# A change to a kernel

A Trainium2 kernel in Tile. Each change is traced through the code before it is run; then its result is given, and at the end why.

## The inputs

From the reference program:

~~~python
D_MODEL = 1024
BATCH = 1
SEQ = 1024
DEPTH = 1
DEC_BATCH = 1
DEC_SEQ = 256
PAST_LEN = 128
DN_HEADS = 4
DN_DK = 128
DN_DV = 128
DN_QK = DN_HEADS * DN_DK
DN_V = DN_HEADS * DN_DV
DN_CHUNK = 64
CONV_K = 5
DN_CONV_CH = 2 * DN_QK + DN_V
SG_GROUPS = 4
SG_GROUP_DIM = 128
SG_WIDTH = SG_GROUPS * SG_GROUP_DIM
SG_CHUNK = 128
N_MEM = 256
XA_HEADS = 4
XA_HEAD_DIM = D_MODEL // XA_HEADS
D_FF = ((8 * D_MODEL + 3 * 256 - 1) // (3 * 256)) * 256
N_IN = DN_CONV_CH + 4 * DN_HEADS + DN_V + 2 * SG_WIDTH + 2 * D_MODEL
EPS = 1e-6
kernel_name = 'hybrid_deltanet_gmlp_memxattn_encoder'
_drawn_inputs = setup_inputs
def setup_inputs(seed: int = 0) -> dict:
    key = jax.random.key(seed)
    ks = iter(jax.random.split(key, 48))
    f32 = jnp.float32
    nrm = lambda shape, fan: jax.random.normal(next(ks), shape, f32) * (fan ** -0.5)
    gain = lambda shape: 1.0 + 0.02 * jax.random.normal(next(ks), shape, f32)
    small = lambda shape: 0.02 * jax.random.normal(next(ks), shape, f32)
    nl = DEPTH
    a_log = jnp.log(jax.random.uniform(next(ks), (nl, 2, DN_HEADS), f32, 1.0, 16.0))
    dt = jnp.exp(jax.random.uniform(next(ks), (nl, 2, DN_HEADS), f32, np.log(1e-3), np.log(1e-1)))
    dt_bias = dt + jnp.log(-jnp.expm1(-dt))
    return {
        'x_prompt': jax.random.normal(next(ks), (BATCH, SEQ, D_MODEL), f32),
        'x_sample': jax.random.normal(next(ks), (DEC_BATCH, DEC_SEQ, D_MODEL), f32),
        'mem_prompt': jax.random.normal(next(ks), (BATCH, N_MEM, D_MODEL), f32),
        'mem_sample': jax.random.normal(next(ks), (DEC_BATCH, N_MEM, D_MODEL), f32),
        'norm_mix_w': gain((nl, D_MODEL)),
        'w_in': nrm((nl, D_MODEL, N_IN), D_MODEL),
        'conv_w': nrm((nl, CONV_K, DN_CONV_CH), CONV_K),
        'dn_a_log': a_log,
        'dn_dt_bias': dt_bias,
        'dn_norm_w': gain((nl, DN_DV)),
        'w_up_a': nrm((nl, DN_V, D_MODEL), DN_V),
        'sg_ln_w': gain((nl, SG_WIDTH)),
        'sg_ln_b': small((nl, SG_WIDTH)),
        'sg_w': nrm((nl, SG_GROUPS, SG_CHUNK, SG_CHUNK), SG_CHUNK),
        'sg_b': small((nl, SG_GROUPS, SG_CHUNK)),
        'w_up_b': nrm((nl, SG_WIDTH, D_MODEL), SG_WIDTH),
        'w_out': nrm((nl, D_MODEL, D_MODEL), D_MODEL),
        'norm_xa_w': gain((nl, D_MODEL)),
        'norm_mem_w': gain((nl, D_MODEL)),
        'xa_w_q': nrm((nl, D_MODEL, D_MODEL), D_MODEL),
        'xa_w_kv': nrm((nl, D_MODEL, 2 * D_MODEL), D_MODEL),
        'xa_w_o': nrm((nl, D_MODEL, D_MODEL), D_MODEL),
        'norm_ffn_w': gain((nl, D_MODEL)),
        'ffn_w_gate_up': nrm((nl, D_MODEL, 2 * D_FF), D_MODEL),
        'ffn_w_down': nrm((nl, D_FF, D_MODEL), D_FF),
        'final_norm_w': gain((D_MODEL,)),
    }
def setup_inputs(seed=0):
    import zlib
    import numpy as np
    out = dict(_drawn_inputs(seed))
    spreads = {}
    factors = {'norm_mix_w': 3.59,
     'dn_norm_w': 7.843,
     'sg_ln_w': 7.599,
     'sg_ln_b': 8.0,
     'sg_b': 8.0,
     'norm_xa_w': 8.0,
     'norm_mem_w': 8.0,
     'norm_ffn_w': 15.284,
     'final_norm_w': 7.883}
    for name, (base, spread) in spreads.items():
        noise = np.random.default_rng([zlib.crc32(name.encode()), seed]).standard_normal(out[name].shape)
        drawn = base * np.exp(spread * noise) if base else spread * noise
        out[name] = __import__('jax').numpy.asarray(drawn.astype(out[name].dtype))
    for name, factor in factors.items():
        out[name] = (out[name] * factor).astype(out[name].dtype)
    return out
~~~

## The kernel

This version passes the check below. Parts that the changes do not touch are left out, as marked.

~~~python
import math
from contextlib import ExitStack
import concourse.bass as bass
import concourse.tile as tile
from concourse import mybir
from concourse._compat import with_exitstack
F32 = mybir.dt.float32
F32R = mybir.dt.float32r
I32 = mybir.dt.int32
AF = mybir.ActivationFunctionType
ALU = mybir.AluOpType
AX = mybir.AxisListType
PSUM = bass.MemoryType.PSUM
DRAM = bass.MemoryType.DRAM
P = 128
D = 1024
KT = D // P
NP, NS = 1024, 256
NTOK = NP + NS
NCH = NTOK // P
NMEM = 256
HEADS = 4
NFF = 2816 // P
EPS = 1e-6
BLOCKS = ((0, 512), (512, 512), (1024, 256))
PAIRS = NFF // 2
GELU_C = 0.044715
GELU_S = math.sqrt(2.0 / math.pi)
C_ID, C_TRI, C_NEG, C_M64, C_M128, C_BD, C_ONE = 0, 128, 384, 640, 768, 896, 900
N_CONST = 901
S_MIX, S_XA, S_MEM, S_FFN, S_FIN, S_CONV, S_DNW, S_LNW, S_LNB = 0, 8, 16, 24, 32, 40, 100, 101, 105
N_SMALL = 109
def f32(ap):
    return ap.bitcast(F32)
# ... lines 35 to 39 left out
class Trunk:
    def __init__(self, ctx, tc, a):
# ... lines 42 to 45 left out
        self.order, self.taken, self.split_done, self.loaded = [], 0, 0, 0
        self.raws, self.tiles = {}, {}
# ... lines 48 to 58 left out
    def main(self, gen):
        for _ in gen:
            self.pump()
    def side(self, gen):
        s = Side(gen, self.clock)
        self.sides.append(s)
        return s
    def finish(self, *which):
        while any(s in self.sides for s in which):
            self.clock = max(self.clock, min(s.at for s in self.sides))
            self.pump()
    def until(self, s, ready):
        while not ready():
            self.clock = max(self.clock, s.at)
            self.pump()
    def mm(self, out, l, r, start=True, stop=True, more=False):
        n = 1
        for x in out.shape[1:]:
            n *= x
        if l.dtype == F32R:
            self.clock += max(n, 16) / 2.4 * (1 if n >= 256 else 4)
        else:
            self.clock += (4 * n / 2.4) if n > 1 else 2
        self.nc.tensor.matmul(out, l, r, start=start, stop=stop, skip_group_check=more)
    def mm3(self, ps, pairs, start=True, stop=True, more=False):
        last = len(pairs) - 1
        for i, (wh, wl, xh, xl) in enumerate(pairs):
            self.mm(ps, wh, xh, start and i == 0, False, more)
            self.mm(ps, wh, xl, False, False, more)
            self.mm(ps, wl, xh, False, stop and i == last, more)
            yield 0
    def tr(self, out, x, ident):
        self.clock += 64
        self.nc.tensor.transpose(out, x, ident)
    def split(self, hi, lo, src, eng=None):
        self.nc.scalar.activation(hi, src, AF.Copy)
        (eng or self.nc.vector).tensor_tensor(out=lo, in0=src, in1=f32(hi), op=ALU.subtract)
    def raw(self):
        return self.wp.tile([P, 1056], F32, tag="raw", name="raw")
    def load(self, i):
        while self.loaded <= i and self.loaded < len(self.order):
            src = self.order[self.loaded][0]
            raw = self.raw()[:, :1024]
            self.nc.sync.dma_start(raw, src)
            self.raws[self.loaded] = raw
            self.loaded += 1
    def split_w(self, i):
        while self.split_done <= i and self.split_done < len(self.order):
            j = self.split_done
            self.load(j)
            key = self.order[j][1]
            p = getattr(self, key)
            hi = p.tile([P, 1024], F32R, tag="whi", name="whi")
            lo = p.tile([P, 1024], F32R, tag="wlo", name="wlo")
            self.split(hi, lo, self.raws.pop(j), self.nc.vector if self.lo_vector else self.nc.gpsimd)
            self.tiles[j] = (hi, lo)
            self.split_done += 1
    def take(self):
        i = self.taken
        self.taken += 1
        self.split_w(i)
        self.load(i + 1)
        return self.tiles.pop(i)
    def ahead(self):
        self.split_w(self.taken)
        self.load(self.taken + 1)
@with_exitstack
def trunk_kernel(ctx: ExitStack, tc: tile.TileContext, a):
    nc = tc.nc
    V, S, G, T, SY = nc.vector, nc.scalar, nc.gpsimd, nc.tensor, nc.sync
    K = Trunk(ctx, tc, a)
    mm, mm3, tr, split = K.mm, K.mm3, K.tr, K.split
    def pool(name, bufs=1, **kw):
        if kw.get("space") != DRAM:
            kw["reuse_waits"] = "tile"
        return tc.tile_pool(name=name, bufs=bufs, **kw)
    cp = ctx.enter_context(pool("const"))
    wp = K.wp = ctx.enter_context(pool("w", 2))
    hp = ctx.enter_context(pool("h"))
    pm = ctx.enter_context(pool("pm", 4, space=PSUM))
    pq = ctx.enter_context(pool("pq", 4, space=PSUM))
    dp = ctx.enter_context(pool("dram", space=DRAM))
    ctx.enter_context(tc.manual_schedule(engines={nc.tensor.engine}))
    fills = [16, 17, 18, 19] + list(range(16))
    plan = []
    n = 0
    for h in range(HEADS):
        for kind in range(3):
            plan.append(("conv", kind, h))
# ... lines 148 to 154 stand in the diff
        elif job[0] == "gate":
            order.append((a["w_g"][job[1]], "wp"))
    order += [(a["w_k"][m], "wp") for m in range(KT)]
    order += [(a["w_v"][h, i], "wp") for h in range(HEADS) for i in range(2)]
    order += [(a["w_ub"][m], "wp") for m in range(KT // 2)]
    order += [(a["w_ua"][m], "wp") for m in range(KT // 2)]
    order += [(a["w_out"][m], "wp" if m < 2 else "wx") for m in range(KT)]
    order += [(a["w_q"][m], "wp") for m in range(KT)]
    order += [(a["w_o"][m], "wp" if m < 2 else "wx") for m in range(KT)]
    K.order = order
    cst = cp.tile([P, N_CONST], F32, name="cst")
    sm = cp.tile([P, N_SMALL], F32, name="sm")
    ident = cst[:, C_ID : C_ID + P]
# ... lines 168 to 171 left out
    one = cst[:, C_ONE : C_ONE + 1]
    def bank(p=pq, tag="b"):
        return p.tile([P, 512], F32, tag=tag, name="bank")
    def wk(w, k, m=P):
        return w[0][:, k * m : (k + 1) * m], w[1][:, k * m : (k + 1) * m]
    def rsqrt(y, x, scratch):
        V.tensor_scalar(out=y.bitcast(I32), in0=x.bitcast(I32), scalar1=-0.5, scalar2=float(0x5F3759DF), op0=ALU.mult, op1=ALU.add)
        for _ in range(3):
            V.scalar_tensor_tensor(out=scratch, in0=y, scalar=-0.5, in1=x, op0=ALU.mult, op1=ALU.mult)
            V.tensor_tensor(out=scratch, in0=scratch, in1=y, op=ALU.mult)
            V.scalar_tensor_tensor(out=y, in0=scratch, scalar=1.5, in1=y, op0=ALU.add, op1=ALU.mult)
    class Norm:
        def __init__(self, p, n):
            self.p, self.n = p, n
            self.acc = p.tile([P, 512], F32, tag="nacc", name="nacc", bufs=2)[:, :n]
            self.k = 0
        def add(self, x, eng=None):
            if self.k == 0:
                S.activation(self.acc, x, AF.Square)
            else:
                sq = self.p.tile([P, 512], F32, tag="nsq", name="nsq", bufs=3)[:, : self.n]
                S.activation(sq, x, AF.Square)
                (eng or V).tensor_tensor(out=self.acc, in0=self.acc, in1=sq, op=ALU.add)
            self.k += 1
        def rest(self, xk, wcol, sink, pace=1300, shared=(), lag=1500, ks=range(KT), inplace=False, ready=None, halves=1, lag2=2800):
            p, n = self.p, self.n
            nb = n // P
            yield lag
            pc = bank()
            for c in range(nb):
                for i in range(halves):
                    mm(pc[:, c : c + 1], self.acc[:, i * n + c * P : i * n + (c + 1) * P], one, i == 0, i == halves - 1)
            y = p.tile([P, 4], F32, tag="nst", name="nst", bufs=2)[:, :nb]
            ms, sc = pc[:, 4 : 4 + nb], pc[:, 8 : 8 + nb]
            V.tensor_scalar(out=ms, in0=pc[:, :nb], scalar1=1.0 / D, scalar2=EPS, op0=ALU.mult, op1=ALU.add)
            rsqrt(y, ms, sc)
            yield lag2
            pb = bank()
            for c in range(nb):
                mm(pb[:, c * P : (c + 1) * P], y[:, c : c + 1].to_broadcast([P, P]), ident)
            while ready is not None and not ready():
                yield 300
            if shared:
                rb = self.acc
                S.activation(rb, pb[:, :n], AF.Copy)
            for k in ks:
                if k in shared:
                    S.activation(xk(k), xk(k), AF.Copy, scale=sm[:, wcol + k : wcol + k + 1])
                    G.tensor_tensor(out=xk(k), in0=xk(k), in1=rb, op=ALU.mult)
                    sink(k, xk(k))
                    continue
                t = xk(k) if shared or inplace else p.tile([P, 512], F32, tag="nsq", name="nt", bufs=3)[:, :n]
                V.scalar_tensor_tensor(out=t, in0=xk(k), scalar=sm[:, wcol + k : wcol + k + 1], in1=pb[:, :n], op0=ALU.mult, op1=ALU.mult)
                sink(k, t)
                yield pace * n / 512
    def norm(p, xk, n, wcol, sink, pace=1300, step=700, lag=1500):
        nm = Norm(p, n)
        for k in range(KT):
            nm.add(xk(k))
            yield step
        yield from nm.rest(xk, wcol, sink, pace, lag=lag)
    def to_h(h, b):
        return lambda k, t: split(h[b][0][:, k, :], h[b][1][:, k, :], t, V if k % 2 else G)
    def act_tiles(p=None):
        p = p or hp
        return [
            (
                p.tile([P, KT, n], F32R, tag=f"hi{b}", name=f"hi{b}"),
                p.tile([P, KT, n], F32R, tag=f"lo{b}", name=f"lo{b}"),
            )
            for b, (_, n) in enumerate(BLOCKS)
        ]
    def proj(ps, w, h, b, ks=range(KT)):
        if (id(h), b) in K.pending:
            K.finish(K.pending.pop((id(h), b)))
        hi, lo = h[b]
        yield from mm3(ps, [(*wk(w, k), hi[:, k, :], lo[:, k, :]) for k in ks], ks[0] == 0, ks[-1] == KT - 1)
    def tile_of(h, evac):
        w = K.take()
        for b, (t0, n) in enumerate(BLOCKS):
            ps = bank(pm)[:, :n]
            yield from proj(ps, w, h, b)
            if b == 0:
                K.ahead()
# ... lines 256 to 259 left out
    ses = ExitStack()
    svp = ses.enter_context(pool("svw", 2))
    xp = ses.enter_context(pool("xin"))
    sv = []
    def x_load(src, t0, n, name):
        x = xp.tile([P, KT, 512], F32, tag="x", name=name)[:, :, :n]
        for k in range(0, KT, 2):
            SY.dma_start(x[:, k : k + 2, :], src[:, k : k + 2, t0 : t0 + n])
        return x
    def sv_raw(half):
        raws = [K.raw() for _ in range(2)]
# ... lines 271 to 314 stand in the diff
    gtd = dp.tile([16, P, NTOK], F32, name="gtd")
    tbd = dp.tile([KT, P, NTOK], F32, name="tbd")
    grd = dp.tile([2, 40, P], F32, name="grd")
    sqd = dp.tile([3, HEADS, P, NS], F32, name="sqd")
    beta = cp.tile([P, 2, 40], F32, name="beta")
    gcol = cp.tile([P, 2, 40], F32, name="gcol")
# ... lines 321 to 337 stand in the diff
    sw = sp.tile([P, 4, P], F32, name="sw")
# ... lines 339 to 345 stand in the diff
        V.tensor_scalar(out=mu[:, cs], in0=mu[:, cs], scalar1=1.0 / 512, scalar2=None, op0=ALU.mult)
# ... lines 347 to 353 stand in the diff
            V.tensor_scalar(out=vg[:, c, :], in0=vg[:, c, :], scalar1=mu[:, c : c + 1], scalar2=rs[:, c : c + 1], op0=ALU.subtract, op1=ALU.mult)
    lns = {}
    def decays():
        S.activation(rows[:, 0:8], rows[:, 0:8], AF.Exp)
        wk5 = sp.tile([P, 5, NCH, 8], F32, name="wk5")
        z, s_, q_, p_, r_ = (wk5[:, i] for i in range(5))
        gm = sp.tile([P, 2, 40], F32, name="gm")
        def cols(dst, d):
            return (
                (dst[:, d, 0:32].rearrange("p (h c) -> p c h", h=4), slice(0, 8)),
                (dst[:, d, 32:40].rearrange("p (h c) -> p c h", h=4), slice(8, 10)),
            )
        S.activation(z, ab[:, :, 0:8], AF.Tanh, scale=0.5)
        for d in range(2):
            for dst, cc in cols(beta, d):
                V.tensor_scalar(out=dst, in0=z[:, cc, 4 * d : 4 * d + 4], scalar1=0.5, scalar2=0.5, op0=ALU.mult, op1=ALU.add)
        V.tensor_tensor(out=r_, in0=ab[:, :, 8:16], in1=rows[:, 8:16].unsqueeze(1).to_broadcast([P, NCH, 8]), op=ALU.add)
        V.scalar_tensor_tensor(out=z, in0=r_, scalar=-1.0, in1=r_, op0=ALU.mult, op1=ALU.max)
        S.activation(z, z, AF.Exp, scale=-1.0)
        yield 1500
        V.tensor_scalar(out=s_, in0=z, scalar1=2.0, scalar2=None, op0=ALU.add)
        V.reciprocal(s_, s_)
        V.tensor_tensor(out=s_, in0=s_, in1=z, op=ALU.mult)
        V.tensor_tensor(out=q_, in0=s_, in1=s_, op=ALU.mult)
        V.tensor_scalar(out=p_, in0=q_, scalar1=1.0 / 17, scalar2=None, op0=ALU.mult)
        for j in (15, 13, 11, 9, 7, 5, 3):
            V.scalar_tensor_tensor(out=p_, in0=p_, scalar=1.0 / j, in1=q_, op0=ALU.add, op1=ALU.mult)
        V.scalar_tensor_tensor(out=p_, in0=p_, scalar=1.0, in1=s_, op0=ALU.add, op1=ALU.mult)
        V.tensor_scalar(out=r_, in0=r_, scalar1=0.0, scalar2=None, op0=ALU.max)
        V.scalar_tensor_tensor(out=p_, in0=p_, scalar=2.0, in1=r_, op0=ALU.mult, op1=ALU.add)
        for d in range(2):
            for dst, cc in cols(gm, d):
                n = cc.stop - cc.start
                V.scalar_tensor_tensor(
                    out=dst, in0=p_[:, cc, 4 * d : 4 * d + 4], scalar=-1.0,
                    in1=rows[:, 4 * d : 4 * d + 4].unsqueeze(1).to_broadcast([P, n, 4]), op0=ALU.mult, op1=ALU.mult)
        gr = sp.tile([40, 2, P], F32, name="gr")
        yield 9000
        pr = bank()
        for d in range(2):
            mm(pr[:40, d * P : (d + 1) * P], gm[:, d, :], tri[d])
        V.tensor_copy(gr, pr[:40, : 2 * P].rearrange("p (d t) -> p d t", d=2))
        SY.dma_start(grd.rearrange("d r t -> r d t"), gr)
        yield 1000
        pt = bank()
# ... lines 399 to 427 stand in the diff
        mm(pw, one.to_broadcast([P, P]), sw.rearrange("p g t -> p (g t)"))
        for g in range(4):
            V.scalar_tensor_tensor(out=bias2[:, g, :], in0=pw[:, g * P : (g + 1) * P], scalar=lnb05[:, g : g + 1], in1=bias2[:, g, :], op0=ALU.mult, op1=ALU.add)
    def mix(g, b, ug):
        t0, n = BLOCKS[b]
        while lns[b] in K.sides:
            yield 300
        yield MIX
        pmx = bank()
        for c in range(n // P):
            mm(pmx[:, c * P : (c + 1) * P], vg[:, t0 // P + c, g * P : (g + 1) * P], sw[:, g, :])
        mx = sp.tile([P, 512], F32, tag="gt", name="mx", bufs=3)[:, :n]
        V.scalar_tensor_tensor(
            out=quad(mx), in0=quad(pmx[:, :n]),
# ... lines 442 to 472 stand in the diff
    des = ExitStack()
    qp = des.enter_context(pool("dn"))
    mine = qp.tile([P, 4], F32, name="mine")
    for i, (x, y) in enumerate(((0, 2), (1, 3), (0, 1), (2, 3))):
        V.scalar_tensor_tensor(out=mine[:, i : i + 1], in0=bdm[:, x : x + 1], scalar=-1.0, in1=bdm[:, y : y + 1], op0=ALU.mult, op1=ALU.subtract)
    def gs():
        return qp.tile([P, 514], F32, tag="gs", name="gs", bufs=3)
    def conv_tile(kind, h, out):
        w = K.take()
        acc = qp.tile([P, NP], F32, tag=f"cv{kind}", name="acc", bufs=1 if kind == 2 else 2)
        wc = S_CONV + 5 * (kind * 4 + h)
        def conv(raw, dst, n):
            for j in range(5):
                wj = sm[:, wc + j : wc + j + 1]
                src = raw[:, j : j + n]
                if j == 0:
                    S.activation(dst, src, AF.Copy, scale=wj)
# ... lines 490 to 493 left out
            S.activation(t, dst, AF.Tanh, scale=0.5)
            yield CONV
            V.scalar_tensor_tensor(out=dst, in0=t, scalar=1.0, in1=dst, op0=ALU.add, op1=ALU.mult)
        def after():
            for b, n in ((0, 510), (1, 514)):
                while len(raws) <= b:
                    yield 300
                yield from conv(raws[b], acc[:, 510 * b : 510 * b + n], n)
            out.append(quad(acc))
            while len(raws) < 3:
                yield 300
            smp = gs()[:, :NS]
            yield from conv(raws[2], smp, NS)
            SY.dma_start(sqd[kind, h], smp)
        def new_raw(*zeros):
            raw = qp.tile([P, 518], F32, tag="craw", name="craw", bufs=3)
            for x in zeros:
                G.memset(raw[:, x : x + 2], 0.0)
            return raw
        raws = []
        K.side(after())
        for b, (t0, n) in enumerate(BLOCKS):
            ps = bank(pm)[:, :n]
            yield from proj(ps, w, x_h, b)
            if b == 0:
                K.ahead()
                first, second = new_raw(0), new_raw(516)
                S.activation(first[:, 2 : 2 + n], ps, AF.Copy)
                G.tensor_copy(second[:, 0:4], first[:, 510:514])
                raws.append(first)
            elif b == 1:
                S.activation(second[:, 4 : 4 + n], ps, AF.Copy)
                raws.append(second)
            else:
                raw = new_raw(0, 258)
                S.activation(raw[:, 2 : 2 + n], ps, AF.Copy)
                raws.append(raw)
# ... lines 531 to 533 left out
    def big(tag, bufs=1):
        return qp.tile([P, 8, P], F32, tag=tag, name=tag, bufs=bufs)
# ... lines 536 to 539 left out
    def dn_batch(bi, qkv, chains):
        cs = slice(8 * bi, 8 * bi + 8)
        cw = qp.tile([P, 20, 8], F32, tag="cw", name="cw", bufs=2)
# ... lines 543 to 548 left out
        for d in range(2):
            gb = big(f"gb{d}")
            SY.dma_start(gb, grd[d, cs, :].unsqueeze(0).to_broadcast([P, 8, P]))
            dec.append(gb)
        yield 2500
        for d in range(2):
            gb = dec[d]
            gc = gcol[:, d, cs]
# ... lines 557 to 560 left out
            V.tensor_tensor(out=bpe_, in0=gl, in1=gc, op=ALU.subtract)
            S.activation(bpe_, bpe_, AF.Exp)
            S.activation(eg_, gc, AF.Exp)
            for c in range(8):
                V.scalar_tensor_tensor(out=gb[:, c, :], in0=gb[:, c, :], scalar=gc[:, c : c + 1], in1=neg[d], op0=ALU.subtract, op1=ALU.add)
# ... lines 566 to 569 left out
            bp.append(bp_), bpe.append(bpe_), egl.append(egl_), eg.append(eg_), neg_eg.append(ne_)
        ssk, ssq, r, scr, r2, iv = (cw[:, i] for i in (0, 1, 2, 3, 6, 7))
        pg = [bank(pm), bank(pm)]
        for b in range(8):
            mm(pg[b // 4][:, (b % 4) * P : (b % 4 + 1) * P], k2[:, b, :], k2[:, b, :])
        junk = gs()[:, :P]
        for b in range(8):
            V.scalar_tensor_tensor(
                out=junk, in0=pg[b // 4][:, (b % 4) * P : (b % 4 + 1) * P], scalar=1.0, in1=ident, op0=ALU.mult, op1=ALU.mult,
# ... lines 579 to 581 left out
        V.tensor_scalar(out=scr, in0=ssk, scalar1=4.0 * EPS, scalar2=None, op0=ALU.add)
        rsqrt(r, scr, r2)
        V.tensor_tensor(out=r2, in0=r, in1=r, op=ALU.mult)
        V.scalar_tensor_tensor(out=iv, in0=r, scalar=0.5, in1=scr, op0=ALU.mult, op1=ALU.mult)
        for d in range(2):
            V.tensor_tensor(out=bp[d], in0=beta[:, d, cs], in1=r2, op=ALU.mult)
            V.tensor_tensor(out=bpe[d], in0=bpe[d], in1=bp[d], op=ALU.mult)
        aT = [big(f"aT{d}", 2) for d in range(2)]
        for hf in range(2):
            hs = slice(4 * hf, 4 * hf + 4)
            pa = bank()
            for c in range(4):
                mm(pa[:, c * P : (c + 1) * P], k2[:, 4 * hf + c, :], q2[:, 4 * hf + c, :])
# ... lines 595 to 606 left out
        for d in range(2):
            for s in range(4):
                q = slice(32 * s, 32 * s + 32)
# ... lines 610 to 620 left out
        for i in range(30, -1, -1):
# ... lines 622 to 624 left out
            V.tensor_tensor(
                out=t3, in0=u3[:, i:, c:].rearrange("p j c -> p c j"),
                in1=XL[:, 32 * i + i : 32 * i + 32].unsqueeze(1).to_broadcast([P, m, n]), op=ALU.mult)
# ... lines 628 to 654 left out
        pc = bank()
# ... lines 656 to 662 left out
        V.tensor_scalar(out=ssq, in0=pc[:, :8], scalar1=4.0 * EPS, scalar2=EPS * P, op0=ALU.add, op1=ALU.mult)
        V.tensor_tensor(out=X[0], in0=X[0], in1=X[1], op=ALU.add)
# ... lines 665 to 700 left out
        halves = [slice(4 * hf, 4 * hf + 4) for hf in range(2)]
# ... lines 702 to 746 left out
        for step in range(nsteps):
            last = step == nsteps - 1
            for grp in groups:
                ws = {}
# ... lines 751 to 802 left out
        sso, ms, t_ = cw[:, 4], cw[:, 5], cw[:, 19]
# ... lines 804 to 807 left out
        V.scalar_tensor_tensor(out=ms, in0=sso, scalar=1.0 / P, in1=ssq, op0=ALU.mult, op1=ALU.add)
        rsqrt(t_, ms, sso)
        yield ROOT[bi]
        V.tensor_tensor(out=o, in0=o, in1=t_.unsqueeze(2).to_broadcast([P, 8, P]), op=ALU.mult)
# ... lines 812 to 825 left out
        S.activation(t, ps, AF.Tanh, scale=0.5)
# ... lines 827 to 831 left out
    def gate_pair(i, j):
        ws = [K.take()]
# ... lines 834 to 845 left out
            t = qp.tile([P, NP], F32, tag=f"cv{kind}", name="acc", bufs=1 if kind == 2 else 2)
# ... lines 847 to 849 left out
    def sample():
# ... lines 851 to 871 left out
        raw = qp.tile([P, 518], F32, tag="craw", name="mraw", bufs=3)[:, :512]
# ... lines 873 to 876 left out
    mhi = hp.tile([P, KT, 512], F32R, tag="hi0", name="mhi")
    mlo = hp.tile([P, KT, 512], F32R, tag="lo0", name="mlo")
# ... lines 879 to 891 left out
    def load_yb():
        for b, (t0, n) in enumerate(BLOCKS):
            hi, lo = yb_h[b]
# ... lines 895 to 899 left out
    def mem_k(m):
        w = K.take()
        ps = bank(pm)
        for k in range(KT):
            wh, wl = wk(w, k)
# ... lines 905 to 913 left out
    def mem_v(h):
        pss = [bank(pm)[:, :256] for _ in range(4)]
        for i in range(2):
            w = K.take()
            for c in range(4):
                cs = slice(c * P, (c + 1) * P)
                for k in range(4):
                    wh, wl = wk(w, k, 256)
# ... lines 922 to 942 left out
    def up_b():
        gate_load()
        for j, (m, b) in enumerate(jobs):
# ... lines 946 to 949 left out
            hi, lo = yb_h[b]
# ... lines 951 to 958 left out
    def load_ya():
        des.close()
        up = K.up = ues.enter_context(pool("up"))
        for b, (t0, n) in enumerate(BLOCKS):
            hi, lo = (up.tile([P, 4, n], F32R, tag=f"{x}{b}", name=f"y{x}{b}") for x in ("hi", "lo"))
# ... lines 964 to 971 left out
        def finish(b, k, t):
            hi, lo = y_h[b]
            V.tensor_tensor(out=t[0], in0=t[0], in1=t[1], op=ALU.mult)
            split(hi[:, k : k + 2, :], lo[:, k : k + 2, :], t[0], V)
        todo = [(b, k) for b in range(3) for k in (0, 2)]
# ... lines 977 to 984 left out
    def rest():
        for m in range(1, KT):
            yield from mem_k(m)
        for h in range(HEADS):
            yield from mem_v(h)
        yield from up_b()
# ... lines 991 to 1006 left out
            ta, tb = (up.tile([P, 512], F32, tag=f"g{x}", name=f"g{x}", bufs=6)[:, :n] for x in "ab")
# ... lines 1008 to 1010 left out
    def up_a():
        for _ in range(3):
            merge_load()
        for j, (m, b) in enumerate(jobs):
# ... lines 1015 to 1018 left out
            hi, lo = y_h[b]
# ... lines 1020 to 1027 left out
    K.lo_vector = False
# ... lines 1029 to 1035 left out
        def parts(self, m, b, ks, ps=None):
# ... lines 1037 to 1046 left out
        def run(self, xsrc, scale, wcol, xpool, store, sinks=None, then=None, ready=None, after=None):
# ... lines 1048 to 1095 left out
    K.wx = wxs.enter_context(pool("wx", 6))
# ... lines 1097 to 1103 left out
    def attend(h, qh, ql, kh, kl, vh, vl, o_h):
        es = {}
        def scores(b, c):
# ... lines 1107 to 1111 left out
            for j in range(2):
                ms = slice(j * 512 + g * NMEM, j * 512 + (g + 1) * NMEM)
# ... lines 1114 to 1130 left out
        todo = [(b, c) for b, (_, n) in enumerate(BLOCKS) for c in range(0, n // P, 2)]
        yield some(todo)
        yield some(todo)
        for b, (t0, n) in enumerate(BLOCKS):
# ... lines 1135 to 1143 left out
            for j in range(2):
# ... lines 1145 to 1155 left out
                else:
                    hi, lo = o_h[b]
# ... lines 1158 to 1161 left out
    for h in range(HEADS):
# ... lines 1163 to 1183 left out
        if h == HEADS - 1:
            o_h = act_tiles()
            raws = []
# ... lines 1187 to 1195 left out
            for b in range(3):
                hi, lo = o_h[b]
                for i in range(3):
                    sl = slice(2 * i, 2 * i + 2)
# ... lines 1200 to 1214 left out
    def sinks(b, x, hs):
        hi, lo = hs[b]
# ... lines 1217 to 1228 left out
    def pair_of(p):
        return tuple(p.tile([P, 1024], F32R, tag=tag, name=tag, bufs=2) for tag in ("whi", "wlo"))
# ... lines 1231 to 1234 left out
    def gu_sa(f):
# ... lines 1236 to 1238 left out
        hi, lo = gu_w[f, 1] = pair_of(wp)
        s = sum_room()
        G.tensor_tensor(out=s[:, 512:], in0=u[:, :512], in1=u[:, 512:], op=ALU.add)
        G.tensor_tensor(out=s[:, :512], in0=s[:, 512:], in1=g[:, :512], op=ALU.add)
# ... lines 1243 to 1248 left out
        G.tensor_tensor(out=s[:, :512], in0=g[:, :512], in1=u[:, :512], op=ALU.add)
        G.tensor_tensor(out=s[:, 512:], in0=gu_w[f, "s2"], in1=g[:, 512:], op=ALU.add)
# ... lines 1251 to 1267 left out
    K.wx = tpool
    r2, t3 = ((Two(), Two()) for _ in range(2))
    def room_of():
        return tuple(tpool.tile([P, 1024], F32R, tag=t, name=t) for t in ("whi", "wlo"))
# ... lines 1272 to 1280 left out
    x0, x1 = room, _ = op.x[:2]
    half = lambda hl, i: tuple(t[:, 4 * i : 4 * i + 4, :] for t in hl)
# ... lines 1283 to 1287 left out
    def combinations():
        normed = K.pending[id(h3), 1]
        while normed in K.sides:
# ... lines 1291 to 1325 left out
    def copied(ps, t=None):
# ... lines 1327 to 1337 left out
        S.activation(t, src, AF.Tanh, scale=0.5)
        V.scalar_tensor_tensor(out=t, in0=t, scalar=1.0, in1=src, op0=ALU.add, op1=ALU.mult)
        return t
    def gate_of(ps, p):
        V.tensor_tensor(out=p, in0=p, in1=ps, op=ALU.add)
# ... lines 1343 to 1345 left out
        V.scalar_tensor_tensor(out=out, in0=u, scalar=sign, in1=t, op0=ALU.mult, op1=ALU.mult)
# ... lines 1347 to 1360 left out
        V.scalar_tensor_tensor(out=r, in0=r, scalar=-1.0, in1=t2, op0=ALU.mult, op1=ALU.subtract)
        SY.dma_start(gq[3, p], r)
        V.tensor_tensor(out=b12, in0=t2, in1=b12, op=ALU.subtract)
        SY.dma_start(gq[4, p], b12)
        t4_ = ff(x2p, "nsq", "t", bufs=3) if f == NFF - 1 else t1
        V.scalar_tensor_tensor(out=t4_, in0=r, scalar=-1.0, in1=t1, op0=ALU.mult, op1=ALU.subtract)
# ... lines 1367 to 1382 left out
        ps = bundles[i]
# ... lines 1384 to 1390 left out
    def b_split(j):
        if j >= 7 * len(bundles):
            return
        ps = bundles[j % len(bundles)]
        t = hp.tile([P, 2, 4, 512], F32R, tag="lo0" if j % 2 else "hi0", name="bhl")
        n = ps.stop - ps.start
        raw = b_raw.pop(j)
        for x in ([0, 1] if n == 3 else [0, 2]):
            sl = slice(x, x + 1 if n == 3 and x == 0 else x + 2)
# ... lines 1400 to 1436 left out
    def sample(ps, w, ks):
# ... lines 1438 to 1440 left out
    def ff_plain():
# ... lines 1442 to 1446 left out
        def first(wg, wu, f):
# ... lines 1448 to 1472 left out
        smp.extend(half(h3[2], i) for i in range(2))
# ... lines 1474 to 1484 left out
    def ff_up(f):
# ... lines 1486 to 1488 left out
        pa, pb = bank(pm), bank(pm)
# ... lines 1490 to 1515 left out
        V.tensor_tensor(out=c22, in0=c22, in1=pe, op=ALU.add)
# ... lines 1517 to 1543 left out
    wa, wb = w_tile(hp, "hi1"), w_tile(hp, "lo1")
# ... lines 1545 to 1550 left out
    def w_load(e, half, us):
        t, k = home[e][us[0]]
        lo, hi = units[us[0]].start, units[us[-1]].stop
# ... lines 1554 to 1557 left out
    def a_prep(i):
# ... lines 1559 to 1572 left out
        elif ph == 4:
            src = p(0, 0)
            V.tensor_tensor(out=src, in0=p(0, 1), in1=p(1, 1), op=ALU.subtract)
        elif ph == 5:
# ... lines 1577 to 1594 left out
    def down_prompt():
        norms = {}
        for b in (1, 0):
            norms[b] = Norm(x2p, 512)
        sums = {}
        for ph, (key, more, half, b, sign) in enumerate(STEPS):
            if not more:
                sums[key] = [bank(pm if key == "a" else pq) for _ in range(4)]
# ... lines 1603 to 1610 left out
            final = (half, b) in ((0, 0), (1, 1), (0, 1), (1, 0)) and ph in (1, 4, 5, 6)
            def evac(m):
                x = x2[b][:, 4 * half + m, :]
                V.scalar_tensor_tensor(out=x, in0=ps[m], scalar=0.5 * sign, in1=x, op0=ALU.mult, op1=ALU.add)
                if final:
                    norms[b].add(x, G)
# ... lines 1617 to 1644 left out
            if ph == 5:
                last_norm(norms[1], 1)
        last_norm(norms[0], 0)
    def last_norm(nm, b):
        t0, n = BLOCKS[b]
        def sink(k, t):
            (SY if k % 2 else S).dma_start(a["yT"][:, k, t0 : t0 + n], t)
        K.side(nm.rest(lambda k: x2[b][:, k, :], S_FIN, sink, PACEF, SHARED[b], LAGF[b], lag2=LAGF2[b]))
    order_s = [2 * p + 1 for p in range(PAIRS)] + [2 * p for p in range(PAIRS)]
    g_s = {}
    def g_room(i, tag, n):
        t = hp.tile([P, 2, n, NS], F32R, tag=tag, name="gs")
        for k in range(i, min(i + n, NFF), 2):
            raw = x2p.tile([P, 512], F32, tag="nsq", name="graw", bufs=3).rearrange("p (k t) -> p k t", k=2)
            for x in range(2):
                SY.dma_start(raw[:, x, :], gsd[order_s[k + x]])
            sl = slice(k - i, k - i + 2)
            split(t[:, 0, sl, :], t[:, 1, sl, :], raw, V)
            for x in range(2):
                g_s[k + x] = t[:, 0, k - i + x, :], t[:, 1, k - i + x, :]
    def sample_loads(u):
        if u == 1:
            g_room(0, "lo2", 4)
        elif u == 3:
            g_room(4, "hi2", 4)
        elif u == 4:
            g_room(8, "lo0", 8)
        elif u == 5:
            x = dpool.tile([P, KT, NS], F32, tag="x2", name="xs2")
            SY.dma_start(x, x2d[:, :, NP:])
            x2.append(x)
    def down_sample():
        for us in ((0,), (1, 2), (3, 4), (5,)):
            w_load(0, 0, us)
        g_room(16, "hi0", 6)
        nm = Norm(x2p, NS)
        his, los = ([t[:, 512 * k : 512 * k + 512] for t in (w0, w1) for k in range(2)] for w0, w1 in zip(pair_of(wp), pair_of(wp)))
        def prep(n):
            if n < 2 * NFF:
                half, i = divmod(n, NFF)
# ... lines 1685 to 1687 left out
                split(his[n % 4], los[n % 4], t[:, k, 512 * half : 512 * half + 512], V)
        for n in range(4):
            prep(n)
        for half in range(2):
            ps = [bank(pm)[:, :NS] for _ in range(4)]
            def product(m, i):
                n = NFF * half + i
                sl = slice(m * P, (m + 1) * P)
                yield from mm3(ps[m], [(his[n % 4][:, sl], los[n % 4][:, sl], *g_s[i])], i == 0, i == NFF - 1)
            for i in range(NFF - 2):
                for m in range(4):
                    yield from product(m, i)
                prep(NFF * half + i + 4)
                if half == 0 and i == 2:
                    for us in ((0,), (1, 2), (3, 4), (5,)):
                        w_load(0, 1, us)
            for m in range(4):
                for i in range(NFF - 2, NFF):
                    yield from product(m, i)
                x = x2[2][:, 4 * half + m, :]
                V.scalar_tensor_tensor(out=x, in0=ps[m], scalar=0.5, in1=x, op0=ALU.mult, op1=ALU.add)
                nm.add(x, V)
            for i in range(NFF - 2, NFF):
                prep(NFF * half + i + 4)
        last_norm(nm, 2)
# ... lines 1713 to 1716 left out
        yield from down_sample()
    K.main(ffn_down())
    K.finish(*K.sides)
FILL = ((0, 0, 5), (0, 0, 4), (0, 0, 4), (0, 0, 0))
FIRST = 12000
LANE = 1.05
SQ, EXP, LEV, LEVT, SCAN = 1800, 4000, 500, 1000, 1000
SC1, SC2, SC3 = 1200, 700, 700
TAIL, ROOT, FIRST_EXP = 3000, (2500, 2500, 2500, 16000, 2500), 3500
YA = 4500
MIX = 6500
A1, A2, A3, A4 = 1200, 800, 2000, 600
# ... lines 1729 to 1735 stand in the diff
    f = {k: np.asarray(v) for k, v in inputs.items()}
    def fm(x):
        return np.ascontiguousarray(x.T.reshape(KT, P, -1).transpose(1, 0, 2))
    def tiles(w):
        k, m = w.shape
        return np.ascontiguousarray(w.reshape(k // P, P, m // P, P).transpose(2, 1, 0, 3)).reshape(m // P, P, k)
    w_in = f["w_in"][0]
    o = {}
    o["xT"] = fm(np.concatenate([f["x_prompt"][0], f["x_sample"][0]], 0))
    o["memT"] = fm(np.concatenate([f["mem_prompt"][0], f["mem_sample"][0]], 0))
    o["w_qkv"] = tiles(w_in[:, :1536])
    o["w_g"] = tiles(np.concatenate([w_in[:, 3088:5136], w_in[:, 1552:2064]], 1))
    o["w_u"] = tiles(w_in[:, 2064:2576])
    sv = np.concatenate([w_in[:, 2576:3088], w_in[:, 1536:1552]], 1)
    o["w_sv"] = np.ascontiguousarray(sv.reshape(KT, P, 2, 264).transpose(2, 1, 0, 3)).reshape(2, P, KT * 264)
# ... lines 1751 to 1756 left out
    o["w_k"] = tiles(kv[:, :D])
    o["w_v"] = np.ascontiguousarray(kv[:, D:].reshape(2, 4, P, 4, 256).transpose(3, 0, 2, 1, 4)).reshape(4, 2, P, 1024)
    o["w_gu"] = tiles(f["ffn_w_gate_up"][0])
    o["w_dn"] = np.ascontiguousarray(f["ffn_w_down"][0].reshape(NFF, P, D))
    col = lambda v: v.reshape(-1, P).T
    conv = f["conv_w"][0].reshape(5, 12, P).transpose(2, 1, 0).reshape(P, 60)
    o["small"] = np.ascontiguousarray(
# ... lines 1764 to 1785 left out
def kernel(**inputs):
# ... lines 1787 to 1800 left out
    y = np.ascontiguousarray(y.transpose(2, 1, 0)).reshape(NTOK, D)
    return np.ascontiguousarray(y[:NP])[None], np.ascontiguousarray(y[NP:])[None]
~~~

## The check

Each version is built for the chip and then run in the instruction-level simulator with its race detector on. The run must end, and the outputs must be finite and agree with the reference within bounds. A version can fail by a data race, a semaphore race, a deadlock, NaN or inf, wrong values, a read of memory that it has not written, or a refusal by the build. The simulator fills memory that was never written with NaN and refuses most reads of bytes that still belong to an earlier tile. Tile gives a tile its slot at its first write; tiles of one tag take their slots in the order in which the code first writes them, while other ready work may be reordered; a deadlock over slots is found when the kernel is built.

## Change 1, to the kernel above

~~~diff
--- before.py
+++ after.py
@@ -148,7 +148,7 @@
             plan += [("gate", i) for i in fills[n : n + FILL[h][kind]]]
             n += FILL[h][kind]
     plan += [("gate", i) for i in fills[n:]]
-    order = [(a["w_u"][g], "wp") for g in range(4)]
+    order = [(a["w_u"][g], "wp") for g in (0, 1, 2, 3, 0, 1)]
     for job in plan:
         if job[0] == "conv":
             order.append((a["w_qkv"][job[1] * 4 + job[2]], "wp"))
@@ -271,44 +271,71 @@
         for i, raw in enumerate(raws):
             SY.dma_start(raw, a["w_sv"][half][:, i * 1056 : (i + 1) * 1056])
         return raws
-    def sv_split(half, raws):
+    def sv_split(half, raws, engs):
         lo = svp.tile([P, 8 * 264], F32R, tag="lo", name="svl")
         hi = svp.tile([P, 8 * 264], F32R, tag="hi", name="svh")
         for i, raw in enumerate(raws):
             sl = slice(i * 1056, (i + 1) * 1056)
-            split(hi[:, sl], lo[:, sl], raw, V if i else G)
+            split(hi[:, sl], lo[:, sl], raw, engs[i])
         sv.append((hi, lo))
-    xs = hp.tile([P, KT, NS], F32, tag="lo1", name="xs")
+    def x_times_w(hi, lo, x, k):
+        w = sm[:, S_MIX + k : S_MIX + k + 1]
+        S.activation(hi, x, AF.Copy, scale=w)
+        V.scalar_tensor_tensor(out=lo, in0=x, scalar=w, in1=f32(hi), op0=ALU.mult, op1=ALU.subtract)
+    def stat(nm, b, halves=1):
+        n = BLOCKS[b][1]
+        nb, c0 = n // P, 2 * b
+        cs = slice(c0, c0 + nb)
+        pc = bank()
+        for c in range(nb):
+            for i in range(halves):
+                mm(pc[:, c : c + 1], nm.acc[:, i * n + c * P : i * n + (c + 1) * P], one, i == 0, i == halves - 1)
+        ms, sc = pc[:, 4 : 4 + nb], pc[:, 8 : 8 + nb]
+        V.tensor_scalar(out=ms, in0=pc[:, :nb], scalar1=1.0 / D, scalar2=EPS, op0=ALU.mult, op1=ALU.add)
+        rsqrt(rcol[:, 0, cs], ms, sc)
+        V.tensor_scalar(out=rcol[:, 1, cs], in0=rcol[:, 0, cs], scalar1=GELU_S * GELU_C, scalar2=None, op0=ALU.mult)
+        V.tensor_scalar(out=rcol[:, 2, cs], in0=ms, scalar1=4.0 * EPS, scalar2=None, op0=ALU.mult)
+    def apply(x, b, pace):
+        n = BLOCKS[b][1]
+        pb = bank()
+        for c in range(n // P):
+            mm(pb[:, c * P : (c + 1) * P], rcol[:, 0, 2 * b + c : 2 * b + c + 1].to_broadcast([P, P]), ident)
+        sink = to_h(x_h, b)
+        for k in range(KT):
+            t = xp.tile([P, 512], F32, tag="nsq", name="nt", bufs=3)[:, :n]
+            V.scalar_tensor_tensor(out=t, in0=x[:, k, :], scalar=sm[:, S_MIX + k : S_MIX + k + 1], in1=pb[:, :n], op0=ALU.mult, op1=ALU.mult)
+            sink(k, t)
+            yield pace
+    def room_h(b):
+        n = BLOCKS[b][1]
+        return tuple(hp.tile([P, KT, n], F32R, tag=f"{x}{b}", name=f"{x}{b}") for x in ("hi", "lo"))
+    xs = hp.tile([P, KT, NS], F32, tag="lo0", name="xs")
+    SY.dma_start(sm, a["small"])
     for k in range(0, KT, 2):
         SY.dma_start(xs[:, k : k + 2, :], a["xT"][:, k : k + 2, NP:])
-    SY.dma_start(sm, a["small"])
     SY.dma_start(cst[:, C_BD:], a["const"][:, C_BD:])
     sv_raw0 = sv_raw(0)
     SY.dma_start(cst[:, :C_BD], a["const"][:, :C_BD])
-    x_h = act_tiles()
-    def first_norm():
-        nm = Norm(xp, 512)
-        for k in range(0, KT, 2):
-            nm.add(xs[:, k : k + 2, :].rearrange("p k t -> p (k t)"))
-        nm.n = NS
-        yield from nm.rest(lambda k: xs[:, k, :], S_MIX, to_h(x_h, 2), 0, lag=0, halves=2)
-    first = K.side(first_norm())
-    sv_split(0, sv_raw0)
+    xsw = hp.tile([P, 2, KT, NS], F32R, tag="hi0", name="xsw")
+    x0w = hp.tile([P, KT, 512], F32R, tag="hi1", name="x0wh"), hp.tile([P, KT, 512], F32R, tag="lo1", name="x0wl")
+    x_h = [None, None, room_h(2)]
+    nm = Norm(xp, 512)
+    for k in range(0, KT, 2):
+        for i in (k, k + 1):
+            x_times_w(xsw[:, 0, i, :], xsw[:, 1, i, :], xs[:, i, :], i)
+        nm.add(xs[:, k : k + 2, :].rearrange("p k t -> p (k t)"))
+    sv_split(0, sv_raw0, (V, V))
     x0 = x_load(a["xT"], 0, 512, "x0")
-    sv_split(1, sv_raw(1))
-    K.finish(first)
+    raws1 = sv_raw(1)
     done = set()
     def other_norms():
-        yield from norm(xp, lambda k: x0[:, k, :], 512, S_MIX, to_h(x_h, 0), 600, 0, LAG0)
-        done.add(0)
         x1_ = x_load(a["xT"], 512, 512, "x1")
-        yield 3000
+        yield X1LAG
         yield from norm(xp, lambda k: x1_[:, k, :], 512, S_MIX, to_h(x_h, 1), 900)
         done.add(1)
         mem = x_load(a["memT"], 0, 512, "mem")
         yield 6000
         yield from norm(xp, lambda k: mem[:, k, :], 512, S_MEM, lambda k, t: SY.dma_start(md[k], t))
-    norms = K.side(other_norms())
     ybd = dp.tile([HEADS, P, NTOK], F32, name="ybd")
     yod = dp.tile([HEADS, P, NTOK], F32, name="yod")
     sgd = dp.tile([HEADS, P, NTOK], F32, name="sgd")
@@ -321,17 +348,18 @@
     h05 = cp.tile([P, 9], F32, name="h05")
     V.tensor_scalar(out=h05, in0=sm[:, S_DNW : S_DNW + 9], scalar1=0.5, scalar2=None, op0=ALU.mult)
     dnw05, lnw05, lnb05 = h05[:, 0:1], h05[:, 1:5], h05[:, 5:9]
-    def gelu2(p, ps, out, n, accum=None):
+    def gelu2(p, ps, out, n, accum=None, r=1.0, rs=GELU_S * GELU_C):
         t = p.tile([P, 512], F32, tag="gt", name="gt", bufs=3)[:, :n]
-        S.activation(t, ps, AF.Square)
+        S.activation(t, ps, AF.Square, scale=r)
         V.scalar_tensor_tensor(out=t, in0=t, scalar=1.0 / GELU_C, in1=ps, op0=ALU.add, op1=ALU.mult)
-        S.activation(t, t, AF.Tanh, scale=GELU_S * GELU_C)
+        S.activation(t, t, AF.Tanh, scale=rs)
         V.scalar_tensor_tensor(out=out, in0=t, scalar=1.0, in1=ps, op0=ALU.add, op1=ALU.mult, accum_out=accum)
     sp = ses.enter_context(pool("sg"))
     ab = sp.tile([P, NCH, 16], F32, name="ab")
     vg = sp.tile([P, NCH, 512], F32, name="vg")
     sums = sp.tile([P, 6, NCH], F32, name="sums")
     s0, s1, var, rs, scr, mu = (sums[:, i, :] for i in range(6))
+    rcol = gcol.rearrange("p d r -> p (d r)")[:, :18].rearrange("p (i c) -> p i c", c=6)
     rows = sp.tile([P, 16], F32, name="rows")
     SY.dma_start(rows[:, 0:8], a["a_log"].to_broadcast([P, 8]))
     SY.dma_start(rows[:, 8:16], a["dt_bias"].to_broadcast([P, 8]))
@@ -339,7 +367,8 @@
     SY.dma_start(sw, a["sg_wT"])
     bias2 = sp.tile([P, 4, P], F32, name="bias2")
     SY.dma_start(bias2, a["sg_b"].unsqueeze(0).to_broadcast([P, 4, P]))
-    def ln(cs):
+    def ln(b):
+        cs = slice(4 * b, min(4 * b + 4, NCH))
         yield 1500
         V.tensor_tensor(out=mu[:, cs], in0=s0[:, cs], in1=s1[:, cs], op=ALU.add)
         V.tensor_scalar(out=scr[:, cs], in0=mu[:, cs], scalar1=-1.0 / 512, scalar2=None, op0=ALU.mult)
@@ -347,7 +376,10 @@
         for c in range(cs.start, cs.stop):
             junk = sp.tile([P, 512], F32, tag="gt", name="junk", bufs=3)
             S.activation(junk, vg[:, c, :], AF.Square, bias=scr[:, c : c + 1], accum_out=var[:, c : c + 1])
-        V.tensor_scalar(out=var[:, cs], in0=var[:, cs], scalar1=1.0 / 512, scalar2=4.0 * EPS, op0=ALU.mult, op1=ALU.add)
+        if b == 1:
+            V.tensor_scalar(out=var[:, cs], in0=var[:, cs], scalar1=1.0 / 512, scalar2=4.0 * EPS, op0=ALU.mult, op1=ALU.add)
+        else:
+            V.scalar_tensor_tensor(out=var[:, cs], in0=var[:, cs], scalar=1.0 / 512, in1=rcol[:, 2, 2 * b : 2 * b + cs.stop - cs.start], op0=ALU.mult, op1=ALU.add)
         yield 2000
         rsqrt(rs[:, cs], var[:, cs], s0[:, cs])
         for c in range(cs.start, cs.stop):
@@ -399,29 +431,32 @@
         for d in range(2):
             tr(pt[:, d * 40 : (d + 1) * 40], gr[:, d, :], ident[:40, :40])
         V.tensor_copy(gcol.rearrange("p d r -> p (d r)"), pt[:, :80])
-    def sgv(b):
-        if b < 2:
-            K.until(norms, lambda: b in done)
-        for half in (0, 1):
-            w = sv[half]
-            nv = 264 if half == 0 else 248
-            for c in range(4 * b, min(4 * b + 4, NCH)):
-                cs = slice((c % 4) * P, (c % 4 + 1) * P)
-                hi, lo = x_h[b]
-                ps = bank(pm)
-                n = 0
-                for k in range(KT):
-                    wh, wl = wk(w, k, 264)
-                    for l, r in ((hi[:, k, cs], wh), (lo[:, k, cs], wh), (hi[:, k, cs], wl)):
-                        mm(ps[:, :264], l, r, n == 0, n == 23)
-                        n += 1
-                    yield 0
-                acc = (s0 if half == 0 else s1)[:, c : c + 1]
-                gelu2(sp, ps[:, :nv], vg[:, c, half * 264 : half * 264 + nv], nv, acc)
-                if half:
-                    V.tensor_copy(ab[:, c, :], ps[:, 248:264])
-        lns[b] = K.side(ln(slice(4 * b, min(4 * b + 4, NCH))))
-        K.ahead()
+    def sgv(half, c, x, scaled, p, late=False, outs=None):
+        w = sv[half]
+        hi, lo = x
+        cs = slice((c % 4) * P, (c % 4 + 1) * P)
+        ps = bank(p) if p is pm else bank()
+        high = [(k, hi, 0) for k in range(KT)], [(k, lo, 0) for k in range(KT)], [(k, hi, 1) for k in range(KT)]
+        todo = [t for z in zip(*high[:2]) for t in z] + high[2] if late else [t for z in zip(*high) for t in z]
+        for n, (k, l, i) in enumerate(todo):
+            mm(ps[:, :264], l[:, k, cs], wk(w, k, 264)[i], n == 0, n == 23)
+            if n % 3 == 2:
+                yield 0
+        if outs is not None:
+            outs.append((half, c, ps))
+        else:
+            sgv_out(half, c, ps, scaled)
+    def sgv_out(half, c, ps, scaled):
+        nv = 264 if half == 0 else 248
+        acc = (s0 if half == 0 else s1)[:, c : c + 1]
+        rc = c % 8 + 4 * (c > 4)
+        r = (rcol[:, 0, rc : rc + 1], rcol[:, 1, rc : rc + 1]) if scaled else (1.0, GELU_S * GELU_C)
+        gelu2(sp, ps[:, :nv], vg[:, c, half * 264 : half * 264 + nv], nv, acc, *r)
+        if half:
+            if scaled:
+                V.tensor_scalar(out=ab[:, c, :], in0=ps[:, 248:264], scalar1=r[0], scalar2=None, op0=ALU.mult)
+            else:
+                V.tensor_copy(ab[:, c, :], ps[:, 248:264])
     def bias():
         V.tensor_scalar(out=bias2, in0=bias2, scalar1=0.5, scalar2=None, op0=ALU.mult)
         pw = bank()
@@ -442,31 +477,64 @@
             scalar=lnw05[:, g : g + 1], in1=bias2[:, g, :].unsqueeze(1).to_broadcast([P, n // P, P]), op0=ALU.mult, op1=ALU.add)
         V.tensor_tensor(out=ug, in0=ug, in1=mx, op=ALU.mult)
         SY.dma_start(ybd[g, :, t0 : t0 + n], ug)
-    ws, mixes = [], []
+    ws, mixes = {}, []
     def sgu(g, b):
         t0, n = BLOCKS[b]
-        if len(ws) == g:
-            ws.append(K.take())
+        if g not in ws or b == 1 and g < 2:
+            ws[g] = K.take()
         ps = bank(pm)[:, :n]
         yield from proj(ps, ws[g], x_h, b)
-        if (g, b) in ((0, 2), (0, 1), (2, 2), (3, 2)):
+        if (g, b) in ((0, 2), (0, 0), (1, 0), (2, 1), (3, 1), (0, 1), (1, 1)):
             K.ahead()
         if len(mixes) > 2:
             K.finish(mixes[-3])
         ug = sp.tile([P, 512], F32, tag="ug", name="ug", bufs=3)[:, :n]
         gelu2(sp, ps, ug, n)
         mixes.append(K.side(mix(g, b, ug)))
-    for b in (2, 0, 1):
-        K.main(sgv(b))
-        if b == 2:
-            bias()
-        elif b == 1:
-            K.side(decays())
-        K.main(sgu(0, b))
-        K.main(sgu(1, b))
-    for g in (2, 3):
-        for b in (2, 0, 1):
+    xsw_ = xsw[:, 0], xsw[:, 1]
+    stat(nm, 2, 2)
+    for c in (8, 9):
+        K.main(sgv(0, c, xsw_, True, pm, c == 8))
+    for k in range(KT):
+        x_times_w(x0w[0][:, k, :], x0w[1][:, k, :], x0[:, k, :], k)
+    nm = Norm(xp, 512)
+    for k in range(KT):
+        nm.add(x0[:, k, :])
+    sv_split(1, raws1, (G, G))
+    outs = []
+    for c in range(3):
+        K.main(sgv(0, c, x0w, True, pm, outs=outs))
+    stat(nm, 0)
+    for half, c, ps in outs:
+        sgv_out(half, c, ps, True)
+    K.main(sgv(0, 3, x0w, True, pm))
+    sample = K.side(apply(xs, 2, 500))
+    for c in (8, 9):
+        K.main(sgv(1, c, xsw_, True, pq))
+    lns[2] = K.side(ln(2))
+    K.finish(sample)
+    x_h[0] = room_h(0)
+    normed = K.side(apply(x0, 0, 1200))
+    for c in range(4):
+        K.main(sgv(1, c, x0w, True, pm))
+    lns[0] = K.side(ln(0))
+    x_h[1] = room_h(1)
+    K.finish(normed)
+    K.ahead()
+    norms = K.side(other_norms())
+    bias()
+    for g in (0, 2):
+        for b in (2, 0):
             K.main(sgu(g, b))
+            K.main(sgu(g + 1, b))
+    K.until(norms, lambda: 1 in done)
+    for half in (0, 1):
+        for c in range(4, 8):
+            K.main(sgv(half, c, x_h[1], False, pm))
+    lns[1] = K.side(ln(1))
+    K.side(decays())
+    for g in (2, 3, 0, 1):
+        K.main(sgu(g, 1))
     K.finish(*K.sides)
     ses.close()
     K.lo_vector = True
@@ -1729,7 +1797,8 @@
 DEC, CONV = 1200, 600
 LAGS, LAGS2, COMB = 17000, 9000, 1500
 PACE1 = 1500
-LAG0, LAGF, LAGF2, PACEF = 7500, (8000, 6000, 1500), (9000, 9000, 2800), 1000
+X1LAG = 3000
+LAGF, LAGF2, PACEF = (8000, 6000, 1500), (9000, 9000, 2800), 1000
 SHARED = ((1, 4, 6), (1, 3, 5, 7), (1, 3, 6))
 def _layout(inputs):
     import numpy as np
~~~

### Trace

1. Hunks, in order.
- `order` gains two entries: `w_u` tiles 0, 1, 2, 3, 0, 1, in pool `w`, tags `whi`, `wlo`, `raw`.
- `sv_split` takes its engines as an argument. New helpers: `x_times_w`, `stat`, `apply`, `room_h`. `xs` moves to tag `lo0`; `xsw` takes `hi0`; `x0w` takes `hi1` and `lo1`; `x_h` is filled piece by piece. `first_norm` and the block-0 part of `other_norms` go.
- `gelu2` gains `r` and `rs`; `rcol` is a view of 18 columns of `gcol`.
- `ln(b)` replaces `ln(cs)`, with another epsilon for b other than 1.
- `sgv` is split into `sgv` and `sgv_out`.
- `sgu` and its driver get a new order; `ws` becomes a dict.
- `LAG0` goes, and `X1LAG` names the former `yield 3000`.

2. Is the algebra right with the norm factor left out of the matmul? `x_times_w` gives hi + lo = x·w, so ps is the true value divided by r, where r = 1/sqrt(mean + EPS).
`AF.Square, scale=r` gives r²ps². Then `(t + 1/GELU_C) * ps` and Tanh with `rs = r*S*C` give tanh(S(v + Cv³)) for v = r·ps. The output `(t+1)*ps` is 2·gelu(v)/r.
The layer norm that follows is invariant per token if epsilon scales by 1/r², which is ms. `rcol[:, 2]` is `ms * 4.0*EPS`, and `ln` adds it to var/512. `rsqrt` writes only y and scratch, so ms is intact. The sums s0 and s1 carry the same factor, and `ab` is multiplied by `r[0]`. Values agree.

3. Do the indices of `rcol` fit its shape [P, 3, 6]? `stat` b=2 writes c0 = 4, columns 4:6; b=0 writes 0:4. `rc = c % 8 + 4*(c > 4)`: c=0 gives 0, c=3 gives 3, c=8 gives 4, c=9 gives 5. `ln(2)` reads 4:6, since its cs is 8:10; `ln(0)` reads 0:4. `apply` reads 2b + c: 4, 5, or 0 to 3. For c=5 the value rc would be 9, but the conditional only slices when `scaled`, and c=4..7 pass False. Every read column is written by `stat` beforehand.

4. `rcol` aliases `gcol`. Does `decays` overwrite it too early? `V.tensor_copy(gcol..., pt)` comes after yields of 1500, 9000 and 1000 in a side begun after `lns[1]`. The last readers of `rcol` are `apply(x0, 0)`, finished by `K.finish(normed)`, the `sgv_out` calls, and `ln(0)`, whose read follows a yield of 1500 and which starts before two rounds of `sgu`. The write is traced last, and Tile tracks the WAR on the tile.

5. Tags of pool `h`, one slot each.
- `hi0`: `xsw`, 2·8·256·4 = 16 KiB, then `room_h(0)`, 8·512·4 = 16 KiB. `xsw` is last read by `sgv(1, 9, xsw_)`; the first write of the next tile is in `apply(x0, 0)`, created afterwards.
- `lo0`: `xs` is last read in `apply(xs, 2)`, and `K.finish(sample)` precedes `room_h(0)`.
- `hi1`, `lo1`: `x0w` is last read by `sgv(1, 3, x0w)`; `room_h(1)` is called after that and first written in `other_norms`.
- `hi2`, `lo2`: written by `apply(xs, 2)` and read by `sgu(0, 2)` afterwards.
No tag grows and no old tile is read after its successor.

6. `to_h(x_h, b)` indexes `h[b]` at call time, so the None entries matter only if a sink runs too early. `x_h[0]` is set before the `apply(x0, 0)` side; `x_h[1]` before `other_norms` is started. `x_h` stays the same list for later `proj` calls.

7. Pool `xin`: tag `x` has one slot. x0 is read by `x_times_w`, `nm.add` and `apply`; `x1_` is loaded inside `other_norms`, which starts after `K.finish(normed)`. `nacc` has two buffers: the first `nm` is read in `stat(nm, 2, 2)` before the name is rebound, and the third accumulator comes after both stats. In `stat`, halves=2 reads acc at i·256 + c·128, ending at 512, which matches how pairs of k were added.

8. PSUM. `stat` closes each column's group before the next start in the bank. The Trainium skill's PSUM page says a first matmul clears bits, not data, over the bank, so finished columns keep their values. In `sgv`, 24 matmuls: start at n=0, stop at n=23; the `late` order is 16 + 8 = 24 as well.
Banks of `pm`: c=8, c=9, then c=0, 1, 2 held in `outs`. Four slots: the fifth bank needs c=8's evacuation, which depends only on `stat(nm, 2, 2)`, traced earlier. `stat(nm, 0)` uses `pq`, and `sgv(0, 3)` is traced after the three evacuations. In `pq`: two stats, c=8, pb, c=9; the fifth needs the first, already traced. No cycle.

9. Weight slots, two per tag, by hand. `K.ahead()` splits 0. (0,2) takes 0, then splits 1. (1,2) takes 1. (0,0) reads 0, then splits 2 into tile 0's slot, whose last reader has just been traced. (1,0): taken is 2, split_done is 3, so nothing is split. (2,2) takes 2. (3,2) takes 3 and splits it there, into tile 1's slot, last read in (1,0). (2,0), (3,0) read 2 and 3. (2,1) reads 2, then splits 4. (3,1) reads 3. (0,1) satisfies `b == 1 and g < 2`, takes 4, which is `w_u[0]`, and splits 5 into 3's slot. (1,1) takes 5, which is `w_u[1]`, then splits 6, the first plan tile, into 4's slot. Indices and releases agree.

10. Raw slots: `sv_raw(1)` follows the tracing of `sv_split(0)`; `sv_split(1, raws1, (G, G))` is traced before the first `K.ahead()`. GpSimd touches only SBUF there.

11. Operand legality. `x_times_w` runs Copy with a [P,1] scale, as `conv` does; its outputs are F32R from ScalarE and VectorE. `stat`'s `rsqrt` has ms and scratch in PSUM. The PSUM page allows VectorE one PSUM tensor input: in each instruction the other is y, in SBUF. `gelu2` pairs t in SBUF with ps. `tensor_scalar` on ps[:, 248:264] has one PSUM input. All start at partition 0.

12. Order of sides. `mix` tests `lns[b]`: keys 2 and 0 exist before the first `sgu`, key 1 before (2,1). `K.until(norms, ...)` precedes the block-1 `sgv`, and `done.add(1)` is reached inside that side. `decays` starts when all ten columns of `ab` are written. `bias()` precedes every mix. The names `sample` and `half` are rebound by later definitions before their later uses. Whether left-out lines use `LAG0` cannot be seen; the only printed use is removed.

13. Weighing. No printed access lacks a writer or an ordered release, and the algebra holds. The riskiest new access is `rcol` lying in `gcol`; it is closed by `decays` being started after `lns[1]` and writing `gcol` only after its last yield. The next riskiest is the reuse of `hi0` and `lo0`, closed by `sgv(1, 9, xsw_)` for `hi0` and by `K.finish(sample)` for `lo0`, both before `room_h(0)`. The forecast is a pass, with remaining doubt in the left-out lines.

Verdict before the run: it passes the check (chance of passing: 82 in 100).

### Result

The version passed the check. It also gave the right result on a Trainium2 chip.

## Why change 1 passed

A near version read memory that it had not written, or went out of bounds:

~~~text
RuntimeError: Attempt to read data for sbuf tensor gcol_152 (id: 26) accessed memory that's uninitialized
~~~

From that version to this one:

~~~diff
--- before.py
+++ after.py
@@ -432,7 +432,6 @@
             tr(pt[:, d * 40 : (d + 1) * 40], gr[:, d, :], ident[:40, :40])
         V.tensor_copy(gcol.rearrange("p d r -> p (d r)"), pt[:, :80])
-    def sgv(half, c, x, scaled, p, late=False):
+    def sgv(half, c, x, scaled, p, late=False, outs=None):
         w = sv[half]
-        nv = 264 if half == 0 else 248
         hi, lo = x
         cs = slice((c % 4) * P, (c % 4 + 1) * P)
@@ -444,4 +443,10 @@
             if n % 3 == 2:
                 yield 0
+        if outs is not None:
+            outs.append((half, c, ps))
+        else:
+            sgv_out(half, c, ps, scaled)
+    def sgv_out(half, c, ps, scaled):
+        nv = 264 if half == 0 else 248
         acc = (s0 if half == 0 else s1)[:, c : c + 1]
         rc = c % 8 + 4 * (c > 4)
@@ -497,8 +502,11 @@
         nm.add(x0[:, k, :])
     sv_split(1, raws1, (G, G))
-    for c in range(4):
-        K.main(sgv(0, c, x0w, True, pm))
-        if c == STAT0:
-            stat(nm, 0)
+    outs = []
+    for c in range(3):
+        K.main(sgv(0, c, x0w, True, pm, outs=outs))
+    stat(nm, 0)
+    for half, c, ps in outs:
+        sgv_out(half, c, ps, True)
+    K.main(sgv(0, 3, x0w, True, pm))
     sample = K.side(apply(xs, 2, 500))
     for c in (8, 9):
@@ -1790,5 +1798,5 @@
 LAGS, LAGS2, COMB = 17000, 9000, 1500
 PACE1 = 1500
-STAT0, X1LAG = 2, 3000
+X1LAG = 3000
 LAGF, LAGF2, PACEF = (8000, 6000, 1500), (9000, 9000, 2800), 1000
 SHARED = ((1, 4, 6), (1, 3, 5, 7), (1, 3, 6))
~~~

The easiest place to break is the per-token factor of block 0. `sgv_out` with `scaled` True hands `gelu2` `rcol[:, 0, rc : rc + 1]` and `rcol[:, 1, rc : rc + 1]`. `rcol` is a view of `gcol`, and only `stat` writes it before `decays` does, much later. `stat(nm, 2, 2)` fills columns 4 and 5 alone; chunks 0 to 3 read columns 0 to 3, which need `stat(nm, 0)`.

In this version chunks 0, 1 and 2 run only their matmuls and append their banks to `outs`. Then `stat(nm, 0)` is issued, then the loop calls `sgv_out(half, c, ps, True)`, then chunk 3 runs. Every read follows its write in program order, so Tile has a write to order it after.

The near version evacuated inside `sgv` and called `stat(nm, 0)` only after chunk 2, by `if c == STAT0:` with `STAT0` 2. Chunks 0 to 2 so read columns nobody had written. The message names tensor `gcol` as uninitialized, which fits; it names no instruction, so the first reader is likely chunk 0's `AF.Square` with `scale=r`. The deciding rule comes from the code and the message: dependencies follow program order, and a read traced before its first writer has nothing to wait for.

The trace in hindsight. The forecast was right. Step 3 decided it, with "Every read column is written by `stat` beforehand": true, but stated without walking the four chunks against the two `stat` calls. Step 8 gives part of that order ("`sgv(0, 3)` is traced after the three evacuations") while counting banks, but does not say that `stat(nm, 0)` stands before those evacuations. Step 13 names the later overwrite of `gcol` by `decays` as the riskiest access; the near version failed at the other end, before the first write.

Recounted and agreeing: column indices 0 to 5, 24 matmuls, five banks over four slots, seven weight tiles over two slots, 16 KiB in `hi0`. The doubt about `LAG0` in left-out lines is settled by the pass.

To carry over. When a scale is moved from a matmul's input to its evacuation, list for each evacuated chunk the column it reads and check that the call which writes that column stands earlier in program order, not merely in the same loop.
